# A change to a kernel

A Trainium2 kernel in Tile. Each change is traced through the code before it is run; then its result is given, and at the end why.

## The inputs

From the reference program:

~~~python
D_MODEL = 1024
BATCH = 1
SEQ = 512
DEPTH = 2
GRID_W = 64
CTX_LEN = 256
EPS = 1e-6
F32 = jnp.float32
W_SSM = 256
SSM_GROUP = 16
SSM_GROUPS = W_SSM // SSM_GROUP
SSM_STATE = 64
W_LRU = 256
LRU_BLOCKS = 8
LRU_BLOCK = W_LRU // LRU_BLOCKS
LRU_CONV = 4
LRU_PAD = (2, 1)
LRU_C = 8.0
DA_HEADS = 4
DA_HEAD = 32
DA_VDIM = 2 * DA_HEAD
W_DA = DA_HEADS * DA_VDIM
ROPE_BASE = 10000.0
Q_BLOCK = 128
LAMBDA_INIT_BASE = 0.8
LAMBDA_INIT_AMP = 0.6
LAMBDA_INIT_RATE = 0.3
GLA_HEADS = 4
GLA_DK = 32
GLA_DV = 64
W_GLA = GLA_HEADS * GLA_DV
GLA_RANK = 16
GLA_TAU = 16.0
GLA_CHUNK = 64
N_BRANCH = 4
W_BRANCH = 256
D_FF = 2816
FFN_CONV = 3
FFN_PAD = (1, 1)
IN_TOTAL = sum(s for _, s in IN_LAYOUT)
ALL_PIECES = tuple(n for n, _ in IN_LAYOUT)
CTX_STATE_PIECES = ('ssm_u', 'lru_x', 'da_k', 'da_v', 'gla_k', 'gla_v', 'gla_a')
kernel_name = 'hybrid_gated_s5_rglru_diffattn_gla_dit'
~~~

The reference program's inputs, by name, type and shape:

~~~text
x: float32 [1, 512, 1024]
c: float32 [1, 1024]
ctx: float32 [1, 256, 1024]
c_ctx: float32 [1024]
w_ada: float32 [2, 1024, 6144]
b_ada: float32 [2, 6144]
norm1_g: float32 [2, 1024]
norm2_g: float32 [2, 1024]
w_in: float32 [2, 1024, 6432]
ssm_lam_re: float32 [2, 2, 16, 64]
ssm_lam_im: float32 [2, 2, 16, 64]
ssm_log_step: float32 [2, 2, 16]
ssm_b_re: float32 [2, 2, 16, 64, 16]
ssm_b_im: float32 [2, 2, 16, 64, 16]
ssm_c_re: float32 [2, 2, 16, 16, 64]
ssm_c_im: float32 [2, 2, 16, 16, 64]
ssm_d: float32 [2, 256]
ssm_w_glu: float32 [2, 256, 256]
lru_conv_w: float32 [2, 4, 256]
lru_conv_b: float32 [2, 256]
lru_wr: float32 [2, 2, 8, 32, 32]
lru_br: float32 [2, 2, 256]
lru_wi: float32 [2, 2, 8, 32, 32]
lru_bi: float32 [2, 2, 256]
lru_lam: float32 [2, 2, 256]
da_q_norm: float32 [2, 32]
da_k_norm: float32 [2, 32]
da_lam: float32 [2, 4, 32]
da_out_norm: float32 [2, 64]
gla_wa2: float32 [2, 2, 16, 128]
gla_ba: float32 [2, 2, 128]
gla_out_norm: float32 [2, 64]
w_branch: float32 [2, 4, 256, 1024]
w_out: float32 [2, 1024, 1024]
w_up: float32 [2, 1024, 5632]
ffn_conv_w: float32 [2, 3, 2816]
ffn_conv_b: float32 [2, 2816]
w_down: float32 [2, 2816, 1024]
~~~

## The kernel

This version passes the check below. Parts that the changes do not touch are left out, as marked.

~~~python
import math
from contextlib import ExitStack, nullcontext
import concourse.bass as bass
import concourse.tile as tile
from concourse import mybir
from concourse._compat import with_exitstack
F32 = mybir.dt.float32
F32R = mybir.dt.float32r
I32 = mybir.dt.int32
AF = mybir.ActivationFunctionType
ALU = mybir.AluOpType
AX = mybir.AxisListType
PSUM = bass.MemoryType.PSUM
DRAM = bass.MemoryType.DRAM
P = 128
D = 1024
KT = 8
NLAT = 512
NCTX = 256
T = NLAT + NCTX
DEPTH = 2
DFF = 2816
FT = DFF // P
EPS = 1e-6
LRU_C = 8.0
DA_HEAD = 32
GLA_DK = 32
NCH = T // 8
LN2_HI = 0.693145751953125
LN2_LO = 1.42860676533018e-06
TWO_PI = (6.28125, 0.0019350051879882812, 3.019916e-07)
MAGIC = 12582912.0
MIXER_FIRST = 1000000
PREP_LAST = 2000
DA_AHEAD = 2
EARLY = 6
VEC = (('b_ada', 48), ('norm1', 8), ('norm2', 8), ('ffn_w', 66), ('ffn_b', 22),
       ('lru_cw', 8), ('lru_cb', 2), ('lru_br', 4), ('lru_bi', 4), ('lru_lam', 4),
       ('q_g', 1), ('k_g', 1), ('da_out', 1), ('gla_ba', 2), ('gla_out', 1), ('da_lam', 4),
       ('lam_re', 16), ('lam_im', 16), ('log_step', 16))
VOFF = {}
NV = 0
for _n, _s in VEC:
    VOFF[_n] = (NV, _s)
    NV += _s
ORDER = ('x', 'cT', 'w_ada', 'w_in', 'w_v', 'w_ga', 'w_branch', 'w_out', 'w_up', 'w_down', 'vec',
         's5_b', 's5_c', 's5_d', 'w_glu', 'lru_w', 'gla_wa2', 'consts', 'masks', 'rope', 'cmask')
CONST = (('ident', 128), ('ones', 1), ('bo32', 128), ('bo64', 128), ('eye16', 16), ('sel', 2), ('hm', 4))
COFF = {}
NC = 0
for _n, _s in CONST:
    COFF[_n] = (NC, _s)
    NC += _s
def f32(ap):
    return ap.bitcast(F32)
@with_exitstack
def backbone(ctx, tc, xT, cT, w_ada, w_in, w_v, w_ga, w_branch, w_out, w_up, w_down, vec,
             s5_b, s5_c, s5_d, w_glu, lru_w, gla_wa2, consts, masks, rope, cmask, out, dbg=None):
    nc = tc.nc
    dbg = dbg or {}
    cpool = ctx.enter_context(tc.tile_pool(name="const", bufs=1))
    hp = ctx.enter_context(tc.tile_pool(name="hp", bufs=1))
    wp = ctx.enter_context(tc.tile_pool(name="wp", bufs=3))
    gp_ = ctx.enter_context(tc.tile_pool(name="gp", bufs=25))
    sp = ctx.enter_context(tc.tile_pool(name="sp", bufs=3))
    dp = ctx.enter_context(tc.tile_pool(name="dp", bufs=1, space=DRAM))
    psum = ctx.enter_context(tc.tile_pool(name="psum", bufs=1, space=PSUM))
    def X(name):
        return gp_.tile([P, T], F32, tag="xa", name=name, bufs=8)
    def Y(name, dt=F32):
        return gp_.tile([P, T], dt, tag="y", name=name, bufs=4)
    def Z(name, shape=None, dt=F32):
        return gp_.tile(shape or [P, T], dt, tag="z", name=name, bufs=8)
    def G(name, shape=None, dt=F32):
        return gp_.tile(shape or [P, T], dt, tag="m", name=name, bufs=8)
    def H(name, shape=None, dt=F32):
        return gp_.tile(shape or [P, 512], dt, tag="h", name=name, bufs=6)
    def Q(name, shape=None, dt=F32):
        return gp_.tile(shape or [P, 256], dt, tag="q", name=name, bufs=5)
    def S(name, n, dt=F32, bufs=2):
        return sp.tile([P, n], dt, tag=name, name=name, bufs=bufs)
    def PF(name):
        return psum.tile([P, 512], F32, tag="f", name=name, bufs=3)
    def PS(name):
        return psum.tile([P, 512], F32, tag="s", name=name, bufs=2)
    def P3(name):
        return psum.tile([P, 3, 512], F32, tag="w", name=name, bufs=1)
    def dump(name, ap):
        if name in dbg:
            n = ap.shape[1] if name[1:2] in "hx" or name[0] in "h" else ap.shape[1]
            if "1_" in name and name[0] != "h":
                n = NLAT
            nc.sync.dma_start(dbg[name][:, :n], ap[:, :n])
    c_raw = cpool.tile([P, KT, 2], F32, name="c_raw")
    nc.sync.dma_start(c_raw, cT)
    vt = [cpool.tile([P, NV], F32, name=f"vec{l}") for l in range(DEPTH)]
    for l in range(DEPTH):
        nc.sync.dma_start(vt[l], vec[l])
    cst = cpool.tile([P, NC], F32, name="cst")
    nc.sync.dma_start(cst, consts)
    def C(n):
        o, s = COFF[n]
        return cst[:, o:o + s]
    msk = cpool.tile([P, 2, P], I32, name="msk")
    ident = C('ident')
    epsc = cpool.tile([P, 1], F32, name="epsc")
    nc.vector.memset(epsc, EPS)
    tiny = cpool.tile([P, 1], F32, name="tiny")
    nc.vector.memset(tiny, 1e-30)
    def V(l, name):
        o, n = VOFF[name]
        return vt[l][:, o:o + n]
    cs = cpool.tile([P, KT, 32], F32, name="cs")
    nc.vector.memset(cs, 0.0)
    csig = cpool.tile([P, KT, 2], F32, name="csig")
# ... lines 116 to 118 left out
    for l in range(DEPTH):
        t = cpool.tile([P, 3, 4], F32, name=f"lru_s{l}")
        nc.scalar.activation(t[:, 0, :], V(l, 'lru_lam'), AF.Abs)
        lru_s.append([t[:, i, :] for i in range(3)])
    for l in range(DEPTH):
        nc.scalar.activation(lru_s[l][0], lru_s[l][0], AF.Exp, scale=-1.0)
    for l in range(DEPTH):
        nc.scalar.activation(lru_s[l][0], lru_s[l][0], AF.Ln, bias=1.0)
    for l in range(DEPTH):
        hsc, hbr, hbi = lru_s[l]
        nc.vector.tensor_scalar_min(hbr, V(l, 'lru_lam'), 0.0)
# ... lines 130 to 133 left out
    LAT = (0, NLAT)
    CTX = (NLAT, T)
    last = [None]
    def load_raw(src, nk=KT, cols=P, tag="wraw"):
        t = wp.tile([P, nk, cols], F32, tag=tag, name="wraw", bufs=3)
        last[0] = nc.sync.dma_start(t, src).ins
        return t
    def after():
        return tc.issue_after(last[0])
    def load_split(src, nk=KT, cols=P):
        raw = load_raw(src, nk, cols)
        hi = wp.tile([P, nk, cols], F32R, tag="whi", name="whi", bufs=3)
        lo = wp.tile([P, nk, cols], F32R, tag="wlo", name="wlo", bufs=3)
        nc.scalar.copy(hi, raw)
        nc.vector.tensor_sub(lo, raw, f32(hi))
        return hi, lo
    def split(u, hi, lo, lo_t, hi_t, scale=None, eng=None):
        if scale is None:
            nc.scalar.copy(hi[:, lo_t:hi_t], u[:, lo_t:hi_t])
            nc.vector.tensor_sub(lo[:, lo_t:hi_t], u[:, lo_t:hi_t], f32(hi[:, lo_t:hi_t]))
        else:
            nc.scalar.activation(hi[:, lo_t:hi_t], u[:, lo_t:hi_t], AF.Copy, scale=scale)
            nc.vector.scalar_tensor_tensor(lo[:, lo_t:hi_t], u[:, lo_t:hi_t], scale, f32(hi[:, lo_t:hi_t]),
                                           op0=ALU.mult, op1=ALU.subtract)
    def proj(name, w, act, sg, use, c0=0, cut=None):
        whi, wlo = w
        n = len(act)
        for (a, b) in sg:
            ps = PF(name)
            step = cut or b - a
            for c in range(a, b, step):
                d = c + step
                for k in range(n):
                    hi, lo = act[k]
                    for (wt, x_, st, sp_) in ((whi, hi, k == 0, False), (whi, lo, False, False),
                                              (wlo, hi, False, k == n - 1)):
                        nc.tensor.matmul(ps[:, c - a:d - a], wt[:, k, c0:c0 + P], x_[:, c:d], start=st, stop=sp_)
            use(ps[:, 0:b - a], a, b)
    def proj_all(name, loads, act, parts, use, tail=2):
        n = len(loads)
        ws = {}
        for m in range(n - tail):
            w = load_split(*loads[m])
            proj(name, w, act, parts, lambda ps, a, b: use(m, ps, a, b))
        ws = [load_split(*loads[m]) for m in range(n - tail, n)]
        for pt in parts:
            for i, m in enumerate(range(n - tail, n)):
                proj(name, ws[i], act, [pt], lambda ps, a, b: use(m, ps, a, b))
    def proj_tok(l, which, h, name):
        vt_ = [Z(f"{name}{i}", [P, 3, 256]) for i in range(2)]
        w2 = [load_split(w_v[l, which][:, 4 * i:4 * i + 4, :], nk=4, cols=256) for i in range(2)]
        for tt in range(T // P):
            ps = PF("ps_v" + name)
            for k in range(KT):
                hi, lo = h[k]
                whi, wlo = w2[k // 4]
                for (a, wt, st, sp_) in ((hi, whi, k == 0, False), (lo, whi, False, False), (hi, wlo, False, k == KT - 1)):
                    nc.tensor.matmul(ps[:, 0:256], a[:, tt * P:(tt + 1) * P], wt[:, k % 4, :], start=st, stop=sp_)
            nc.scalar.copy(vt_[tt // 3][:, tt % 3, :], ps[:, 0:256])
        return vt_
    def mmf(name, terms, sg, use):
        for (a, b) in sg:
            ps = PS(name)
            for i, (lhsT, rhs) in enumerate(terms):
                nc.tensor.matmul(ps[:, 0:b - a], lhsT, rhs[:, a:b], start=i == 0, stop=i == len(terms) - 1)
            use(ps[:, 0:b - a], a, b)
    mods = [cpool.tile([P, 48, 2], F32, name=f"mod{l}") for l in range(DEPTH)]
    def ada(l, pairs, first=False):
        mod = mods[l]
        def close(pr, ps, sb, prev):
            if ps is None:
                ps = PF("ps_ac")
            for j in range(2):
                with tc.issue_after(prev) if prev is not None else nullcontext():
                    nc.tensor.matmul(ps[:, 2 * P + 2 * j:2 * P + 2 * j + 2], sb[:, j * P:(j + 1) * P], C('sel'),
                                     start=True, stop=True)
            b0 = pr // KT * 2 * KT + pr % KT
            b = slice(b0, b0 + KT + 1, KT)
            nc.vector.tensor_tensor(mod[:, b, :], ps[:, 2 * P:2 * P + 4].rearrange("p (a b) -> p a b", b=2),
                                    V(l, 'b_ada')[:, b].unsqueeze(2).broadcast_to([P, 2, 2]), op=ALU.add)
        pend = None
        for i, pr in enumerate(pairs):
            ps = PF("ps_ada")
            for j in range(2):
                raw = load_raw(w_ada[l, pr, j], nk=4, cols=2 * P, tag=("wraw", "whi", "wlo")[(2 * i + j) % 3] if first else "wraw")
                for g in range(4):
                    mi = nc.tensor.matmul(ps[32 * g:32 * g + 32, 0:2 * P], cs[:, 4 * j + g, :], raw[:, g, :],
                                          start=j == 0, stop=j == 1, tile_position=(0, 32 * g))
                if j == 0 and first:
                    yield mi.ins
            if first:
                sb = gp_.tile([P, 2 * P], F32, tag="gate", name="adas", bufs=2)
            else:
                sb = S("adas", 2 * P)
            nc.scalar.copy(sb, ps[:, 0:2 * P])
            if first:
                if pend is not None:
                    close(*pend, mi.ins)
                pend = (pr, ps, sb)
                yield mi.ins
            else:
                yield
                close(pr, ps, sb, None)
                yield
        if pend is not None:
            close(*pend, None)
    FIRST = range(KT)
    REST = range(KT, 3 * KT)
    def norm_mod(l, x, g, sh, sc, parts, marks=(None, None)):
        mod = mods[l]
        A = S("modA", 16)
        A3 = A.rearrange("p (k i) -> p k i", i=2)
        for k in range(KT):
            nc.vector.tensor_scalar(A3[:, k, :], mod[:, sc * KT + k, :], 1.0, g[:, k:k + 1], ALU.add, ALU.mult)
        res = []
        for k in range(KT):
            hi = hp.tile([P, T], F32R, tag=f"hh{k}", name="hi")
            lo = hp.tile([P, T], F32R, tag=f"hl{k}", name="lo")
            res.append((hi, lo))
        pn = P3("ps_n")
        acc = None
        for k in range(KT):
            sq = G("sq")
            for (a, b) in parts:
                nc.scalar.activation(sq[:, a:b], x[k][:, a:b], AF.Square)
                if acc is not None:
                    nc.vector.tensor_add(sq[:, a:b], acc[:, a:b], sq[:, a:b])
            acc = sq
            if k == KT - 1:
                warm = S("n_warm", 1)
                nc.scalar.activation(warm, sq[:, 0:1], AF.Sqrt)
        ms, rs, nw = S("n_ms", 6), S("n_rs", 6), S("n_nw", 6)
        pr = {}
        for i, (a, b) in enumerate(parts):
            t0, t1 = a // P, b // P
            pt = pn[:, 0, :] if i == 0 else PS("ps_n")
            for t in range(t0, t1):
                with tc.issue_after(marks[0]) if marks[0] is not None else nullcontext():
                    nc.tensor.matmul(pt[:, t:t + 1], acc[:, t * P:(t + 1) * P], C('ones'), start=True, stop=True)
            mv, rv, nv = ms[:, t0:t1], rs[:, t0:t1], nw[:, t0:t1]
            nc.vector.tensor_scalar(mv, pt[:, t0:t1], 1.0 / D, EPS, ALU.mult, ALU.add)
            nc.scalar.activation(rv, mv, AF.Sqrt)
            nc.vector.reciprocal(rv, rv)
            nc.vector.tensor_mul(nv, rv, rv)
            nc.vector.tensor_mul(nv, nv, mv)
            nc.vector.tensor_scalar(nv, nv, -0.5, 1.5, ALU.mult, ALU.add)
            nc.vector.tensor_mul(rv, rv, nv)
            pb = PS("ps_n") if i else None
            for t in range(t0, t1):
                pr[t] = (pb if i else pn[:, 1 + t // 4, :], (t - t0) % 4 * P)
                with tc.issue_after(marks[1]) if marks[1] is not None else nullcontext():
                    nc.tensor.matmul(pr[t][0][:, pr[t][1]:pr[t][1] + P], rs[:, t:t + 1].broadcast_to([P, P]), ident,
                                     start=True, stop=True)
        for (a, b) in parts:
            cuts = [(max(a, c), min(b, d), i) for i, (c, d) in enumerate((LAT, CTX)) if max(a, c) < min(b, d)]
            for k in range(KT):
                hi, lo = res[k]
                full = G("full")
                for (c, d, i) in cuts:
                    pb, o = pr[c // P]
                    nc.vector.tensor_mul(full[:, c:d], x[k][:, c:d], pb[:, o:o + d - c])
                    nc.scalar.activation(full[:, c:d], full[:, c:d], AF.Identity, scale=A3[:, k, i:i + 1],
                                         bias=mod[:, sh * KT + k, i:i + 1])
                nc.scalar.copy(hi[:, a:b], full[:, a:b])
                nc.vector.tensor_sub(lo[:, a:b], full[:, a:b], f32(hi[:, a:b]))
        return res
    def group_rstd(src, bo, n, sg, name):
        a, b = sg[0][0], sg[-1][1]
        sq = G(name + "sq")
        nc.scalar.activation(sq[:, a:b], src[:, a:b], AF.Square)
        r = G(name + "rs")
        def use(ps, a, b):
            nc.scalar.activation(r[:, a:b], ps, AF.Ln, bias=epsc, scale=1.0 / n)
        mmf(name + "ss", [(bo, sq)], sg, use)
        nc.scalar.activation(r[:, a:b], r[:, a:b], AF.Exp, scale=-0.5)
        return r
# ... lines 310 to 324 left out
    def cmul(o_re, o_im, a_re, a_im, b_re, b_im, t1, t2, neg_im=False):
        tt = nc.vector.tensor_tensor
        tt(t1, a_re, b_re, op=ALU.mult)
        tt(t2, a_im, b_im, op=ALU.mult)
        tt(o_re, t1, t2, op=ALU.subtract)
        tt(t1, a_re, b_im, op=ALU.mult)
        tt(t2, a_im, b_re, op=ALU.mult)
        tt(o_im, t1, t2, op=ALU.add)
    s5w = []
    for l in range(DEPTH):
        s5w.append(dict(
            win=dp.tile([2, 2, P, 8 * P], F32, name=f"s5win{l}"),
            wout=dp.tile([2, 2, P, 8 * P], F32, name=f"s5wout{l}"),
            k=dp.tile([2, P, 240], F32, name=f"s5k{l}"),
            ph=dp.tile([2, 2, P, 8 * NCH], F32, name=f"s5ph{l}"),
            r8=cpool.tile([P, 16], F32, name=f"s5r8{l}")))
    def first():
        return tc.high_priority(offset=MIXER_FIRST)
    def s5_prep(l):
        W = s5w[l]
# ... lines 345 to 367 left out
        pw = sp.tile([P, 2, 9, 16], F32, tag="p_pw", name="p_pw", bufs=1)
# ... lines 369 to 383 left out
        px = sp.tile([P, 2, 2, 16], F32, tag="p_px", name="p_px", bufs=1)
# ... lines 385 to 406 left out
        for d in range(2):
# ... lines 408 to 413 left out
            L = 1
            cur = 0
            while L < NCH:
# ... lines 417 to 422 left out
                if L < NCH:
                    o = 1 - cur
                    s8 = slice(d * 8, d * 8 + 8)
                    cmul(px[:, o, 0, s8], px[:, o, 1, s8], px[:, cur, 0, s8], px[:, cur, 1, s8],
                         px[:, cur, 0, s8], px[:, cur, 1, s8], t1[:, s8], t2[:, s8])
# ... lines 428 to 431 left out
        for hf in range(2):
            kps = []
            for d in range(2):
# ... lines 435 to 455 left out
                def pwb(ri, n, rev):
                    t = pw[:, ri, 0:n, o:o + 4]
                    t = t.rearrange("p k g -> p g k")
                    if rev:
                        t = t[:, :, ::-1]
                    return t
                for g in range(4):
# ... lines 463 to 468 left out
                    v.tensor_tensor(cli[:, g], cr, pi, op=ALU.mult)
                    v.tensor_tensor(u2[:, g], ci, pr, op=ALU.mult)
                    if g % 2:
                        yield
# ... lines 473 to 482 left out
                for g in range(4):
                    for ri, cl in ((0, clr), (1, cli)):
                      with first():
                        nc.tensor.matmul(kp[32 * g:32 * g + 32, 0:P], bd[:, ri, g, :],
                                         cl[:, g, k0:k0 + 8, :].rearrange("p k c -> p (k c)"),
# ... lines 488 to 495 left out
                for ri, bl, sgn in ((0, blr, ALU.subtract), (1, bli, ALU.add)):
                    for g in range(4):
                        pr = pwb(0, 8, d == 0)[:, g].unsqueeze(2).broadcast_to([P, 8, 16])
                        pi = pwb(1, 8, d == 0)[:, g].unsqueeze(2).broadcast_to([P, 8, 16])
                        b0 = bb[:, 0, g].unsqueeze(1).broadcast_to([P, 8, 16])
                        b1 = bb[:, 1, g].unsqueeze(1).broadcast_to([P, 8, 16])
                        v.tensor_tensor(bl[:, g], b0, pr if ri == 0 else pi, op=ALU.mult)
                        v.tensor_tensor(u1[:, g], b1, pi if ri == 0 else pr, op=ALU.mult)
                    v.tensor_tensor(bl, bl, u1, op=sgn)
                    yield
                    pt = P3("ps_bt")[:, 0, :]
                    for g in range(4):
                      with first():
                        nc.tensor.transpose(pt[:, g * P:(g + 1) * P], bl[:, g].rearrange("p k c -> p (k c)"), ident)
                    wt = H("wint")
# ... lines 511 to 519 left out
            mi = v.tensor_add(kt[:, 7, :], f3[:, 0, :], b3[:, 7, :])
            with tc.issue_after(mi.ins):
                v.tensor_tensor(dd, dd, C('eye16'), op=ALU.mult)
            v.tensor_add(kt[:, 7, :], kt[:, 7, :], dd)
            nc.gpsimd.dma_start(W['k'][hf], kt.rearrange("p k c -> p (k c)"))
            yield
    def s5_u(l, h, sg_all):
        ud = dp.tile([2, 8, 16, 8, NCH], F32, name=f"s5u{l}")
        for i in range(2):
            w = load_split(w_in[l, 0 * 2 + i])
            us = Z("us", [P, 8, NCH])
            def use(ps, a, b):
                nc.scalar.copy(us[:, :, a // 8:b // 8], ps.rearrange("p (j s) -> p s j", s=8))
            proj("ps_u", w, h, sg_all, use)
            nc.sync.dma_start(ud[i].rearrange("g c s j -> (g c) (s j)"), us.rearrange("p s j -> p (s j)"))
        return ud
    def s5_mix(l, ud, lat_only):
        W = s5w[l]
        e = NLAT if lat_only else T
        nj = e // 8
        U = [Z(f"U{i}", [P, 8, NCH]) for i in range(2)]
        for i in range(2):
            nc.sync.dma_start(U[i], ud[i].rearrange("g c s j -> (c s) g j"))
        yd = dp.tile([2, 8, 16, 2, 4, NCH], F32, name=f"s5y{l}")
        pieces = [[(slice(1, 33), slice(64, 96)), (slice(33, 96), slice(0, 63))],
                  [(slice(1, 96), slice(95, 0, -1))]]
        outs = [[(slice(0, 64), slice(32, 96)), (slice(64, 96), slice(0, 32))],
                [(slice(0, 96), slice(95, None, -1))]]
        v = nc.vector
        fl = lambda t: t.rearrange("p g n -> p (g n)")
        def pair(name):
            t = G(name, [P, 2, 4, NCH])
            return t, t[:, 0], t[:, 1]
# ... lines 553 to 592 left out
        def readout(hf, hs):
# ... lines 594 to 600 left out
            for g in range(4):
                tt_ = Q("toep", [P, 2, P])
                for g2 in range(2):
                    kv = W['k'][hf, g * 32 + g2 * 16:g * 32 + g2 * 16 + 16, 7 * 16:7 * 16 + P]
                    kv = bass.AP(kv.tensor, kv.offset, [kv.ap[0], (-16, 8), kv.ap[1]])
                    nc.sync.dma_start(tt_[:, g2, :], kv)
                toep.append(tt_)
            py = [PS("ps_y") for _ in range(2)]
            prev = [None, None]
            for g in range(4):
                for g2 in range(2):
                    gi = (hf * 4 + g) * 2 + g2
                    q = slice(64 * g2, 64 * g2 + 64)
                    pv = py[g2][:, g * NCH:(g + 1) * NCH]
                    with (tc.issue_after(prev[g2]) if prev[g2] is not None else nullcontext()):
                        for d in (1, 0):
                            for ri in range(2):
                                nc.tensor.matmul(pv, wo[d * 2 + ri][q, g * P:(g + 1) * P], hs[d][ri][q, g, :],
                                                 start=d == 1 and ri == 0, stop=False)
                        mi = nc.tensor.matmul(pv, toep[g][:, g2, :], U[gi // 8][:, gi % 8, :], start=False, stop=True)
                    prev[g2] = mi.ins
            ysb = G("ysb", [P, 2, 4, NCH])
            for g2 in range(2):
# ... lines 624 to 637 left out
            yf = G("yf", [P, 8, NCH])
            nc.sync.dma_start(yf[:, :, :nj], yd[i].rearrange("t c a g j -> (c a g) t j")[:, :, :nj])
            z = G("s5z")
            nc.scalar.activation(z[:, :e].rearrange("p (j t) -> p t j", t=8), yf[:, :, :nj], AF.Gelu_apprx_tanh)
            zs.append(z)
        wg = H("wglu", [P, 2, 256])
        nc.sync.dma_start(wg, w_glu[l])
        sg = [LAT] if lat_only else [LAT, CTX]
        res = []
        for m in range(2):
            t = G("s5t")
            def use(ps, a, b):
                nc.scalar.activation(t[:, a:b], ps, AF.Tanh, scale=0.5)
            mmf("ps_glu", [(wg[:, k, m * P:(m + 1) * P], zs[k]) for k in range(2)], sg, use)
            v.scalar_tensor_tensor(t[:, :e], t[:, :e], 1.0, zs[m][:, :e], op0=ALU.add, op1=ALU.mult)
            hi, lo = Y("yhi", dt=F32R), Y("ylo", dt=F32R)
            split(t, hi, lo, 0, e, scale=0.5)
            res.append((hi, lo))
            yield
        return res
    def lru_in(l, h, sg_all, sg):
        v = nc.vector
        e = sg[-1][1]
        cw, cb = V(l, 'lru_cw'), V(l, 'lru_cb')
        xcs, gys = [], []
        for i in range(2):
            w = load_split(w_in[l, 2 + i])
            xc = Z("xc")
            def use(ps, a, b):
                nc.scalar.activation(xc[:, a:b], ps, AF.Identity, scale=cw[:, i * 4 + 2:i * 4 + 3], bias=cb[:, i:i + 1])
                for k, off in ((0, -2), (1, -1), (3, 1)):
                    lo_, hi_ = max(a, a - off), min(b, b - off)
                    v.scalar_tensor_tensor(xc[:, lo_:hi_], ps[:, lo_ + off - a:hi_ + off - a],
                                           cw[:, i * 4 + k:i * 4 + k + 1], xc[:, lo_:hi_], op0=ALU.mult, op1=ALU.add)
            proj("ps_lx", w, h, sg_all, use)
            xcs.append(xc)
        for i in range(2):
            w = load_split(w_in[l, 4 + i])
            gy = Z("gy")
            proj("ps_ly", w, h, sg, lambda ps, a, b: nc.scalar.activation(gy[:, a:b], ps, AF.Gelu_apprx_tanh))
            gys.append(gy)
        return xcs, gys
    def lru_mix(l, xcs, gys, lat_only):
        v = nc.vector
        e = NLAT if lat_only else T
        hsc, hbr, hbi = lru_s[l]
        res = []
        for i in range(2):
            hsum = None
            for d in range(2):
                c = d * 2 + i
                wt = sp.tile([P, 2, P], F32, tag="lruw", name="lruw", bufs=2)
                nc.sync.dma_start(wt, lru_w[l, d, i])
                tr, ti, a, th = G("tr"), G("ti"), G("la"), G("lth")
                dst = (tr, ti)
                bb_ = (hbr, hbi)
                for j in range(2):
                    pw_ = PS("ps_ri")
                    nc.tensor.matmul(pw_, wt[:, j, :], xcs[i][:, 0:NLAT], start=True, stop=True)
                    nc.scalar.activation(dst[j][:, 0:NLAT], pw_, AF.Tanh, scale=0.5, bias=bb_[j][:, c:c + 1])
                pw_ = PS("ps_ri")
                for j in range(2):
                    nc.tensor.matmul(pw_[:, j * NCTX:(j + 1) * NCTX], wt[:, j, :], xcs[i][:, NLAT:T], start=True, stop=True)
                for j in range(2):
                    nc.scalar.activation(dst[j][:, NLAT:T], pw_[:, j * NCTX:(j + 1) * NCTX], AF.Tanh, scale=0.5,
                                         bias=bb_[j][:, c:c + 1])
                nc.scalar.activation(th, tr, AF.Tanh, scale=hsc[:, c:c + 1], bias=hsc[:, c:c + 1])
                nc.scalar.activation(a, tr, AF.Exp, scale=hsc[:, c:c + 1], bias=hsc[:, c:c + 1])
                nc.scalar.activation(tr, a, AF.Square)
                v.scalar_tensor_tensor(th, tr, 1.0, th, op0=ALU.add, op1=ALU.mult)
                nc.scalar.activation(th, th, AF.Sqrt, scale=-0.25, bias=tiny)
                v.scalar_tensor_tensor(ti, ti, 1.0, xcs[i], op0=ALU.add, op1=ALU.mult)
                v.tensor_mul(ti, ti, th)
                hh = G("lh")
                if d == 0:
                    v.tensor_tensor_scan(hh[:, NLAT:T], a[:, NLAT:T], ti[:, NLAT:T], 0.0, ALU.mult, ALU.add)
                    v.tensor_tensor_scan(hh[:, 0:NLAT], a[:, 0:NLAT], ti[:, 0:NLAT], hh[:, T - 1:T], ALU.mult, ALU.add)
                    hsum = hh
                else:
                    v.tensor_tensor_scan(hh[:, ::-1], a[:, ::-1], ti[:, ::-1], 0.0, ALU.mult, ALU.add)
                    v.tensor_add(hsum[:, :e], hsum[:, :e], hh[:, :e])
                yield
            v.tensor_mul(hsum[:, :e], hsum[:, :e], gys[i][:, :e])
            hi, lo = Y("yhi", dt=F32R), Y("ylo", dt=F32R)
            split(hsum, hi, lo, 0, e)
            res.append((hi, lo))
            yield
        return res
    def da_qk(l, h, i, sg_all, sg):
        qk = []
        for which, base, s_ in (("q", 6, sg), ("k", 8, sg_all)):
            w = load_split(w_in[l, base + i])
            z = Z("dz" + which)
            proj("ps_" + which, w, h, s_, lambda ps, a, b: nc.scalar.copy(z[:, a:b], ps))
            qk.append(z)
        return qk
    def da_prep(l, i, qk, sg, qgs, rp):
        v = nc.vector
        stk = []
        for which, z, s_, gain in (("q", qk[0], sg, qgs), ("k", qk[1], [LAT, CTX], V(l, 'k_g'))):
# ... lines 738 to 748 left out
            dd = dp.tile([4, 2, 32, T], F32, name=f"dstk{l}{i}{which}")
# ... lines 750 to 753 left out
    def da_stack(stk, hh, sg):
# ... lines 755 to 769 left out
        return res
    def da_mix(l, qks, vt_, lat_only):
        v = nc.vector
        e = NLAT if lat_only else T
        sg = [LAT] if lat_only else [LAT, CTX]
        lam_init = 0.8 - 0.6 * math.exp(-0.3 * l)
        lp = V(l, 'da_lam')
        pr = S("d_pr", 2)
        v.tensor_mul(pr[:32], lp[:32].rearrange("p (a b) -> p a b", b=2)[:, :, 0],
                     lp[:32].rearrange("p (a b) -> p a b", b=2)[:, :, 1])
        pl = PS("ps_lam")
        nc.tensor.matmul(pl[:, 0:2], C('ones')[:32].broadcast_to([32, P]), pr[:32], start=True, stop=True)
        le = S("d_le", 2)
        nc.scalar.copy(le, pl[:, 0:2])
# ... lines 784 to 822 left out
        def values(hd, qt, k0, l2, ps_):
# ... lines 824 to 830 left out
            for (t0, t1) in (((0, 4), (4, 6)) if k0 == 0 else ((4, 6),)):
# ... lines 832 to 836 left out
                for kt in range(t0, t1):
                    wT[kt] = w_[:, (kt - t0) * P:(kt - t0 + 1) * P]
            rows = slice(64 * (hd % 2), 64 * (hd % 2) + 64)
            po = PS("ps_o")
            for kt in range(k0 // P, 6):
# ... lines 842 to 845 left out
        def finish():
            nonlocal o
            if pend[0][1] == 0 and pend[0][0] % 2 == 0:
                o = G("do")
            values(*pend[0])
            if pend[0][1] == e // P - 1 and pend[0][0] % 2 == 1:
                res.append(da_out(l, o, og, e, sg))
            del pend[0]
# ... lines 854 to 863 left out
    def da_out(l, o, og, e, sg):
        r = group_rstd(o, C('bo64'), 64, sg, "do")
        nc.vector.scalar_tensor_tensor(o[:, :e], o[:, :e], og, r[:, :e], op0=ALU.mult, op1=ALU.mult)
        hi, lo = Y("yhi", dt=F32R), Y("ylo", dt=F32R)
        split(o, hi, lo, 0, e)
        return hi, lo
    def gla_in(l, h, sg_all, sg):
        e = sg[-1][1]
        ga = Z("ga")
        w = load_raw(w_ga[l], cols=32)
        for (a, b) in sg_all:
            ps = PF("ps_ga")
            for k in range(KT):
                hi, lo = h[k]
                g = k % 4
                q = slice(32 * g, 32 * g + 32)
                for x_, st, sp_ in ((hi, k < 4, False), (lo, False, k >= 4)):
                    nc.tensor.matmul(ps[q, 0:b - a], w[:, k, :], f32(x_)[:, a:b], start=st, stop=sp_, tile_position=(0, 32 * g))
            nc.scalar.copy(ga[:, a:b], ps[:, 0:b - a])
        w = load_split(w_in[l, 12])
        q = Z("gq")
        proj("ps_gq", w, h, sg, lambda ps, a, b: nc.scalar.activation(q[:, a:b], ps, AF.Copy, scale=GLA_DK ** -0.5))
        w = load_split(w_in[l, 13])
        k = Z("gk")
        proj("ps_gk", w, h, sg_all, lambda ps, a, b: nc.scalar.copy(k[:, a:b], ps))
        vt_ = proj_tok(l, 1, h, "gv")
        sgs = []
        for i in range(2):
            w = load_split(w_in[l, 16 + i])
            t = Z("gsg")
            def use(ps, a, b):
                nc.scalar.activation(t[:, a:b], ps, AF.Tanh, scale=0.5)
                nc.vector.scalar_tensor_tensor(t[:, a:b], t[:, a:b], 1.0, ps, op0=ALU.add, op1=ALU.mult)
            proj("ps_gg", w, h, sg, use)
            sgs.append(t)
        return ga, q, k, vt_, sgs
    def gla_mix(l, ga, q, k, vt_, sgs, lat_only):
        v = nc.vector
        e = NLAT if lat_only else T
        sg = [LAT] if lat_only else [LAT, CTX]
        wa = Q("g_wa", [P, 2, P])
# ... lines 905 to 912 left out
            def use(ps, a, b):
                nc.scalar.activation(t[:, a:b], ps, AF.Abs, bias=ba[:, d:d + 1])
                v.tensor_scalar(m[:, a:b], ps, ba[:, d:d + 1], 0.0, ALU.add, ALU.min)
# ... lines 916 to 965 left out
        def scores(tt):
            As = []
            for d in range(2):
# ... lines 969 to 975 left out
                A = H("gA")
# ... lines 977 to 990 left out
        def values(tt, A, sb_):
            po = PS("ps_go")
            prev = None
            for pr_ in range(2):
                for cc in range(2):
                    oc = pr_ * P + cc * 64
                    c = tt * 2 + cc
                    with (tc.issue_after(prev) if prev is not None else nullcontext()):
                        for d in range(2):
                            nc.tensor.matmul(po[:, oc:oc + 64],
                                             sb_[d][:, cc, 2 * pr_:2 * pr_ + 2, :].rearrange("p h v -> p (h v)"),
                                             dirs[d][0][:, c * 64:c * 64 + 64], start=d == 0, stop=False)
                        for hh in range(2):
                            h = 2 * pr_ + hh
                            mi = nc.tensor.matmul(po[64 * hh:64 * hh + 64, oc:oc + 64],
                                                  vt_[tt // 3][:, tt % 3, 64 * h:64 * h + 64],
                                                  A[:, h * P + cc * 64:h * P + cc * 64 + 64], start=False, stop=True)
                    prev = mi.ins
            for i in range(2):
                nc.scalar.copy(o[i][:, tt * P:(tt + 1) * P], po[:, i * P:(i + 1) * P])
        pend = None
        for tt in range(e // P):
            nxt = scores(tt)
            if pend is not None:
                values(*pend)
            pend = nxt
            yield
        values(*pend)
# ... lines 1019 to 1027 left out
        return res
    def drain(gen):
        while True:
            try:
                next(gen)
            except StopIteration as s:
                return s.value
    def chain(*gens):
        for g in gens:
            yield from g
    def zipgen(main, fill, n):
        for _ in main:
            for _ in range(n):
                next(fill, None)
            yield
    def weave(main, fill, n=1, flush=True):
        val = None
        while True:
            try:
                next(main)
            except StopIteration as st:
                val = st.value
                break
            for _ in range(n):
                next(fill, None)
        if flush:
            for _ in fill:
                pass
        return val
    def gate(l, b, m, h, sg, t):
        w = load_split(w_in[l, 18 + b * 8 + m])
        proj("ps_g", w, h, sg, lambda ps, a, b: nc.scalar.activation(t[:, a:b], ps, AF.Tanh, scale=0.5))
        return t
    def merge_branch(l, b, h, y, acc, sg, first, gates=()):
        v = nc.vector
        wb = None
        for m in range(KT):
# ... lines 1065 to 1068 left out
            else:
                t = gate(l, b, m, h, sg, gp_.tile([P, T], F32, tag="gate", name="gate", bufs=2))
            if first:
                acc.append(X("acc"))
            def use(ps, a, b):
                dst = acc[m] if first else t
                v.scalar_tensor_tensor(dst[:, a:b], t[:, a:b], 1.0, ps, op0=ALU.add, op1=ALU.mult)
                if not first:
                    v.tensor_add(acc[m][:, a:b], acc[m][:, a:b], t[:, a:b])
            proj("ps_p", wb, y, sg, use, c0=(m % 4) * P)
            yield
    def out_proj(l, acc, x, sg, parts):
        e = sg[-1][1]
        hs = []
        for k in range(KT):
            hi = hp.tile([P, T], F32R, tag=f"hh{k}", name="hi")
            lo = hp.tile([P, T], F32R, tag=f"hl{k}", name="lo")
            split(acc[k], hi, lo, 0, e, scale=0.5)
            hs.append((hi, lo))
        def use(m, ps, a, b):
            i = 0 if a < NLAT else 1
            nc.vector.scalar_tensor_tensor(x[m][:, a:b], ps, mods[l][:, 2 * KT + m, i:i + 1], x[m][:, a:b],
                                           op0=ALU.mult, op1=ALU.add)
        proj_all("ps_wo", [(w_out[l, m],) for m in range(KT)], hs, parts, use)
    def ffn(l, h, x, sg, side):
        e = sg[-1][1]
        v = nc.vector
        groups = [(0, 6), (6, 12), (12, 17), (17, 22)]
        cw, cb = V(l, 'ffn_w'), V(l, 'ffn_b')
        for (f0, f1) in groups:
            us = []
            for f in range(f0, f1):
                wg = load_split(w_up[l, f, 1])
                y = Y("fy")
                def use(ps, a, b):
                    n = b - a
                    nc.scalar.activation(y[:, a:b], ps, AF.Identity, scale=cw[:, f * 3 + 1:f * 3 + 2], bias=cb[:, f:f + 1])
                    v.scalar_tensor_tensor(y[:, a + 1:b], ps[:, 0:n - 1], cw[:, f * 3:f * 3 + 1],
                                           y[:, a + 1:b], op0=ALU.mult, op1=ALU.add)
                    v.scalar_tensor_tensor(y[:, a:b - 1], ps[:, 1:n], cw[:, f * 3 + 2:f * 3 + 3],
                                           y[:, a:b - 1], op0=ALU.mult, op1=ALU.add)
                proj("ps_fg", wg, h, sg, use, cut=256 if f == 0 else None)
                nc.scalar.activation(y[:, :e], y[:, :e], AF.Gelu_apprx_tanh)
                wa = load_split(w_up[l, f, 0])
                proj("ps_fa", wa, h, sg, lambda ps, a, b: v.tensor_mul(y[:, a:b], ps, y[:, a:b]))
                hi, lo = Z("uhi", dt=F32R), G("ulo", dt=F32R)
                split(y, hi, lo, 0, e)
                us.append((hi, lo))
                side()
            def use(m, ps, a, b):
                i = 0 if a < NLAT else 1
                v.scalar_tensor_tensor(x[m][:, a:b], ps, mods[l][:, 5 * KT + m, i:i + 1], x[m][:, a:b],
                                       op0=ALU.mult, op1=ALU.add)
            proj_all("ps_fd", [(w_down[l, m][:, f0:f1, :], f1 - f0) for m in range(KT)], us, sg, use,
                     2 if f1 == FT else 0)
    def mixer(gen):
        with tc.high_priority(offset=MIXER_FIRST):
            return drain(gen)
    x = [X(f"x{k}") for k in range(KT)]
    for k in range(KT):
        nc.sync.dma_start(x[k], xT[k])
    nc.sync.dma_start(msk, masks)
    prep = s5_prep(0)
    next(prep)
    marks = list(ada(0, FIRST, True))
    sg_all = [LAT, CTX]
    for l in range(DEPTH):
        lat_only = l == DEPTH - 1
        sg = [LAT] if lat_only else sg_all
        if l == 0:
            h = norm_mod(l, x, V(l, 'norm1'), 0, 1, [(0, T)], (marks[3], marks[5]))
        else:
            with first():
                h = norm_mod(l, x, V(l, 'norm1'), 0, 1, sg_all)
        for k in range(KT):
            dump(f"h{l}_{k}", f32(h[k][0]))
        if l == 0:
            xd = xT
        else:
            xd = dp.tile([KT, P, T], F32, name="x_spill")
            for k in range(KT):
                nc.gpsimd.dma_start(xd[k][:, :NLAT], x[k][:, :NLAT])
        if l == 0:
            with tc.high_priority(offset=-PREP_LAST):
                drain(prep)
        rest = ada(l, REST)
        acc = []
        li = lru_in(l, h, sg_all, sg)
        yl = mixer(lru_mix(l, *li, lat_only))
        ud = s5_u(l, h, sg_all)
        gi = gla_in(l, h, sg_all, sg)
        yg = mixer(gla_mix(l, *gi, lat_only))
        ys = mixer(s5_mix(l, ud, lat_only))
        drain(zipgen(merge_branch(l, 1, h, yl, acc, sg, True), rest, 1))
        qk0 = da_qk(l, h, 0, sg_all, sg)
        dv = proj_tok(l, 0, h, "dv")
        qk1 = da_qk(l, h, 1, sg_all, sg)
        yd_ = mixer(da_mix(l, (qk0, qk1), dv, lat_only))
        drain(zipgen(merge_branch(l, 3, h, yg, acc, sg, False), rest, 1))
        drain(zipgen(merge_branch(l, 0, h, ys, acc, sg, False), rest, 1))
        early = [gate(l, 2, m, h, sg, H("gate")) for m in range(EARLY if lat_only else 0)]
        drain(zipgen(merge_branch(l, 2, h, yd_, acc, sg, False, early), rest, 1))
        drain(rest)
        for nm, yy in (("yb", yl), ("yd", yg), ("yc", yd_), ("ya", ys)):
            for i in range(2):
                dump(f"{nm}{l}_{i}", f32(yy[i][0]))
        e = sg[-1][1]
        x = [X(f"x{k}") for k in range(KT)]
        with after():
            for k in range(KT):
                nc.sync.dma_start(x[k][:, :e], xd[k][:, :e])
        parts = [(0, 256), (256, NLAT)] if lat_only else sg_all
        out_proj(l, acc, x, sg, parts)
        for k in range(KT):
            dump(f"xm{l}_{k}", x[k])
        with first():
            h = norm_mod(l, x, V(l, 'norm2'), 3, 4, parts)
        if l + 1 < DEPTH:
            nxt = ada(l + 1, FIRST)
            side = lambda: next(nxt, None)
            with tc.high_priority(offset=-PREP_LAST):
                drain(s5_prep(l + 1))
        else:
            side = lambda: None
        ffn(l, h, x, sg, side)
        for k in range(KT):
            dump(f"xo{l}_{k}", x[k])
    for k in range(KT):
        nc.sync.dma_start(out[k], x[k][:, :NLAT])
OUT_SHAPE = (KT, P, NLAT)
def constants():
    import numpy as np
    f = np.float32
    c = {}
    c['ident'] = np.eye(P, dtype=f)
    c['ones'] = np.ones((P, 1), f)
    i = np.arange(P)
    c['bo32'] = (i[:, None] // 32 == i[None] // 32).astype(f)
    c['bo64'] = (i[:, None] // 64 == i[None] // 64).astype(f)
    row = np.repeat(np.arange(NLAT // 64), 64).astype(f)
    col = np.tile(np.arange(64), NLAT // 64).astype(f)
    inv = (1.0 / (10000.0 ** (np.arange(0, 16, 2, dtype=f) / f(16)))).astype(f)
    dd = i % 32
    ang = np.where((dd < 16)[:, None], row[None] * inv[dd % 8][:, None], col[None] * inv[dd % 8][:, None]).astype(f)
    cosn = np.cos(ang).astype(f)
    sinn = (np.sin(ang) * np.where(dd % 16 < 8, -1.0, 1.0)[:, None]).astype(f)
    t = np.arange(T)
    cm = np.broadcast_to((t % 64 != 0).astype(f), (P, T))
    c['eye16'] = (i[:, None] % 16 == np.arange(16)[None]).astype(f)
    c['sel'] = (i[:, None] % 32 == np.arange(2)[None]).astype(f)
    c['hm'] = (i[:, None] // 32 == np.arange(4)[None]).astype(f)
    cc = np.concatenate([c[n] for n, _ in CONST], axis=1)
    j, q = i[:, None], i[None]
    same = j // 64 == q // 64
    m = np.stack([same & (j <= q), same & (j >= q)], axis=1).astype(np.int32)
    return cc, m, np.stack([cosn, sinn]), cm
def pack(inp):
    import numpy as np
    g = {k: np.asarray(v) for k, v in inp.items()}
    L = DEPTH
    A = {}
    tok = np.concatenate([g['x'][0], g['ctx'][0]], axis=0)
    A['xT'] = tok.T.reshape(KT, P, T)
    A['cT'] = np.stack([g['c'][0], g['c_ctx']], axis=-1).reshape(KT, P, 2).transpose(1, 0, 2)
    def blk(w, cols=P):
        _, K, Cc = w.shape
        return w.reshape(L, K // P, P, Cc // cols, cols).transpose(0, 3, 2, 1, 4)
    A['w_ada'] = g['w_ada'].reshape(L, 2, 4, P, 3, 2, KT, P).transpose(0, 4, 6, 1, 3, 2, 5, 7).reshape(L, 24, 2, P, 4, 2 * P)
    wi = g['w_in']
    f = np.arange(256).reshape(2, 8, 16)
    py = f.reshape(2, 4, 2, 16).transpose(0, 3, 2, 1).reshape(-1)
    A['w_in'] = blk(np.concatenate([wi[:, :, :2304], wi[:, :, 2336:]], axis=2))
    A['w_v'] = np.stack([blk(wi[:, :, 1280:1536], 256)[:, 0], blk(wi[:, :, 1792:2048], 256)[:, 0]], axis=1)
    A['w_ga'] = blk(wi[:, :, 2304:2336], 32)[:, 0]
    wb = g['w_branch'].copy()
    wb[:, 0] = wb[:, 0][:, py]
    A['w_branch'] = wb.reshape(L, 4, 2, P, 2, 512).transpose(0, 1, 4, 3, 2, 5)
    A['w_out'] = blk(g['w_out'])
    A['w_up'] = g['w_up'].reshape(L, KT, P, 2, FT, P).transpose(0, 4, 3, 2, 1, 5)
    A['w_down'] = blk(g['w_down'])
    def fm(v):
        return v.reshape(L, -1, P).transpose(0, 2, 1)
    def rep(v):
        return np.tile(v, (1, P // v.shape[1]))[:, :, None]
    def s5v(v):
        return v.reshape(L, 2, 8, P).transpose(0, 3, 1, 2).reshape(L, P, 16)
    lam4 = np.zeros((L, P, 4), np.float32)
    lam4[:, :32] = g['da_lam'].transpose(0, 2, 1)
    parts = {
        'b_ada': fm(g['b_ada']), 'norm1': fm(g['norm1_g']), 'norm2': fm(g['norm2_g']),
        'ffn_w': g['ffn_conv_w'].transpose(0, 2, 1).reshape(L, FT, P, 3).transpose(0, 2, 1, 3).reshape(L, P, 66),
        'ffn_b': fm(g['ffn_conv_b']),
        'lru_cw': g['lru_conv_w'].transpose(0, 2, 1).reshape(L, 2, P, 4).transpose(0, 2, 1, 3).reshape(L, P, 8),
        'lru_cb': fm(g['lru_conv_b']), 'lru_br': fm(g['lru_br'].reshape(L, -1)),
        'lru_bi': fm(g['lru_bi'].reshape(L, -1)), 'lru_lam': fm(g['lru_lam'].reshape(L, -1)),
        'q_g': rep(g['da_q_norm']), 'k_g': rep(g['da_k_norm']), 'da_out': rep(g['da_out_norm']),
        'gla_ba': g['gla_ba'].transpose(0, 2, 1), 'gla_out': rep(g['gla_out_norm']), 'da_lam': lam4,
# ... lines 1266 to 1269 left out
    def s5m(re, im):
        z = np.stack([re, im], axis=2)
        z = z.reshape(L, 2, 2, 2, 4, 2, 64, 16)
        return z.transpose(0, 1, 3, 5, 6, 2, 4, 7).reshape(L, 2, 2, P, 2, 4, 16)
    A['s5_b'] = s5m(g['ssm_b_re'], g['ssm_b_im'])
    A['s5_c'] = s5m(g['ssm_c_re'].transpose(0, 1, 2, 4, 3), g['ssm_c_im'].transpose(0, 1, 2, 4, 3))
    d = g['ssm_d'].reshape(L, 8, 2, 1, 16)
    A['s5_d'] = np.broadcast_to(d, (L, 8, 2, 16, 16)).reshape(L, 2, P, 16).transpose(0, 2, 1, 3)
    A['w_glu'] = g['ssm_w_glu'][:, py][:, :, py].reshape(L, 2, P, 256).transpose(0, 2, 1, 3)
    lw = np.zeros((L, 2, 2, P, 2, P), np.float32)
    for t, nm in enumerate(('lru_wr', 'lru_wi')):
# ... lines 1281 to 1283 left out
    A['lru_w'] = lw
    wa = np.zeros((L, 32, 2, P), np.float32)
    for dd in range(2):
        wa[:, 16 * dd:16 * dd + 16, dd] = g['gla_wa2'][:, dd]
    A['gla_wa2'] = np.tile(wa, (1, 4, 1, 1))
    A['consts'], A['masks'], A['rope'], A['cmask'] = constants()
    return {k: np.ascontiguousarray(v) for k, v in A.items()}
def kernel(**inputs):
# ... lines 1292 to 1299 left out
    for name, a in packed.items():
        arrays[f"in_{name}_dram"] = a
        args.append(nc.dram_tensor(f"in_{name}_dram", a.shape, _mybir.dt.from_np(a.dtype), kind="ExternalInput").ap())
    o = nc.dram_tensor("out_0_dram", OUT_SHAPE, F32, kind="ExternalOutput").ap()
    with _tile.TileContext(nc, schedule_with_timeline_sim=True) as tc:
        backbone(tc, *args, o)
    r = _run(nc, [arrays], core_ids=[0])
    got = r.results[0]["out_0_dram"]
    return _np.ascontiguousarray(got.reshape(D, NLAT).T).reshape(1, NLAT, D)
~~~

## The check

Each version is built for the chip and then run in the instruction-level simulator with its race detector on. The run must end, and the outputs must be finite and agree with the reference within bounds. A version can fail by a data race, a semaphore race, a deadlock, NaN or inf, wrong values, a read of memory that it has not written, or a refusal by the build. The simulator fills memory that was never written with NaN and refuses most reads of bytes that still belong to an earlier tile. Tile gives a tile its slot at its first write; tiles of one tag take their slots in the order in which the code first writes them, while other ready work may be reordered; a deadlock over slots is found when the kernel is built.

## Change 1, to the kernel above

~~~diff
--- before.py
+++ after.py
@@ -34,10 +34,14 @@
 PREP_LAST = 2000
 DA_AHEAD = 2
 EARLY = 6
+FILL1 = 0
+FILL2 = 1
 VEC = (('b_ada', 48), ('norm1', 8), ('norm2', 8), ('ffn_w', 66), ('ffn_b', 22),
        ('lru_cw', 8), ('lru_cb', 2), ('lru_br', 4), ('lru_bi', 4), ('lru_lam', 4),
        ('q_g', 1), ('k_g', 1), ('da_out', 1), ('gla_ba', 2), ('gla_out', 1), ('da_lam', 4),
        ('lam_re', 16), ('lam_im', 16), ('log_step', 16))
+PAIRS = ([(k, KT + k) for k in range(KT)] + [(2 * KT + k, 2 * KT + k + 1) for k in range(0, KT, 2)]
+         + [(3 * KT + k, 4 * KT + k) for k in range(KT)] + [(5 * KT + k, 5 * KT + k + 1) for k in range(0, KT, 2)])
 VOFF = {}
 NV = 0
 for _n, _s in VEC:
@@ -207,8 +211,8 @@
                 with tc.issue_after(prev) if prev is not None else nullcontext():
                     nc.tensor.matmul(ps[:, 2 * P + 2 * j:2 * P + 2 * j + 2], sb[:, j * P:(j + 1) * P], C('sel'),
                                      start=True, stop=True)
-            b0 = pr // KT * 2 * KT + pr % KT
-            b = slice(b0, b0 + KT + 1, KT)
+            b0, b1 = PAIRS[pr]
+            b = slice(b0, b1 + 1, b1 - b0)
             nc.vector.tensor_tensor(mod[:, b, :], ps[:, 2 * P:2 * P + 4].rearrange("p (a b) -> p a b", b=2),
                                     V(l, 'b_ada')[:, b].unsqueeze(2).broadcast_to([P, 2, 2]), op=ALU.add)
         pend = None
@@ -238,7 +242,8 @@
         if pend is not None:
             close(*pend, None)
     FIRST = range(KT)
-    REST = range(KT, 3 * KT)
+    REST = range(KT, 20)
+    LAST = range(20, 24)
     def norm_mod(l, x, g, sh, sc, parts, marks=(None, None)):
         mod = mods[l]
         A = S("modA", 16)
@@ -1153,6 +1158,9 @@
                 drain(prep)
         rest = ada(l, REST)
         acc = []
+        if l > 0:
+            for _ in range(FILL1):
+                next(rest)
         li = lru_in(l, h, sg_all, sg)
         yl = mixer(lru_mix(l, *li, lat_only))
         ud = s5_u(l, h, sg_all)
@@ -1183,14 +1191,14 @@
             dump(f"xm{l}_{k}", x[k])
         with first():
             h = norm_mod(l, x, V(l, 'norm2'), 3, 4, parts)
+        nxt = chain(ada(l, LAST), *([ada(l + 1, FIRST)] if l + 1 < DEPTH else []))
+        for _ in range(FILL2):
+            next(nxt)
         if l + 1 < DEPTH:
-            nxt = ada(l + 1, FIRST)
-            side = lambda: next(nxt, None)
             with tc.high_priority(offset=-PREP_LAST):
                 drain(s5_prep(l + 1))
-        else:
-            side = lambda: None
-        ffn(l, h, x, sg, side)
+        ffn(l, h, x, sg, lambda: next(nxt, None))
+        drain(nxt)
         for k in range(KT):
             dump(f"xo{l}_{k}", x[k])
     for k in range(KT):
@@ -1233,7 +1241,8 @@
     def blk(w, cols=P):
         _, K, Cc = w.shape
         return w.reshape(L, K // P, P, Cc // cols, cols).transpose(0, 3, 2, 1, 4)
-    A['w_ada'] = g['w_ada'].reshape(L, 2, 4, P, 3, 2, KT, P).transpose(0, 4, 6, 1, 3, 2, 5, 7).reshape(L, 24, 2, P, 4, 2 * P)
+    wa = g['w_ada'].reshape(L, 2, 4, P, 6 * KT, P)[:, :, :, :, np.array(PAIRS).reshape(-1)].reshape(L, 2, 4, P, 24, 2, P)
+    A['w_ada'] = wa.transpose(0, 4, 1, 3, 2, 5, 6).reshape(L, 24, 2, P, 4, 2 * P)
     wi = g['w_in']
     f = np.arange(256).reshape(2, 8, 16)
     py = f.reshape(2, 4, 2, 16).transpose(0, 3, 2, 1).reshape(-1)
~~~

### Trace

1. The diff in order.
 - FILL1 = 0 and FILL2 = 1 are new constants.
 - PAIRS lists 24 column pairs of the modulation vector.
 - `close` takes its columns of `mod` ([P, 48, 2]) from PAIRS.
 - REST becomes pairs 8..19 and LAST becomes 20..23.
 - A FILL1 loop is added before `lru_in`.
 - `nxt` becomes a chain of `ada(l, LAST)` and, for l = 0, `ada(1, FIRST)`. FILL2 steps are taken before the FFN, each `side` call takes one more, and the rest is drained after `ffn`.
 - `pack` reorders the columns of `w_ada`.
 - Tags touched: "f" (PSUM, 3 slots), "adas" (2 slots), "wraw" (3 slots). No shape of an SBUF tile changes.

2. PAIRS and the slice. Entries 0..7 are (k, 8+k), 8..11 are (16,17), (18,19), (20,21), (22,23), 12..19 are (24+k, 32+k), and 20..23 are (40,41), (42,43), (44,45), (46,47). That is 8+4+8+4 = 24, and the pairs cover all 48 columns once. For pair 0, `slice(b0, b1 + 1, b1 - b0)` is slice(0, 9, 8), columns 0 and 8. For pair 8 it is slice(16, 18, 1), columns 16 and 17. For pair 23 it is slice(46, 48, 1), columns 46 and 47. Each gives two columns, so the [P, 2, 2] operands of the add still match, with one PSUM input on VectorE and an fp32 SBUF output.

3. Does `pack` send the right weights? The last axis of `w_ada`, 6144 columns, becomes (48, 128), and is indexed with 48 entries to (24, 2, 128). The array (L, 2, 4, P, 24, 2, P) under transpose (0, 4, 1, 3, 2, 5, 6) becomes (L, 24, 2, P, 4, 2, P), reshaped to [L, 24, 2, P, 4, 256]. The load `w_ada[l, pr, j]` therefore keeps its [P, 4, 256] shape, with the first 128 columns for b0 and the last 128 for b1. The local name `wa` is reassigned by `wa = np.zeros(...)` only after the array has been stored. The bias `V(l, 'b_ada')[:, b]` uses the same slice. Weights, bias and destination agree.

4. REST against its readers. Without `first`, `ada` yields twice a pair: once after `nc.scalar.copy(sb, ps[:, 0:2 * P])`, once after `close(pr, ps, sb, None)`. Twelve pairs need 24 steps. Four `merge_branch` passes offer at most 8 each, and `drain(rest)` finishes whatever remains in any case. So columns 16..39 are written in program order before `out_proj` reads `2 * KT + m` and before `norm_mod(..., 3, 4, parts)` reads 24..39. The FILL1 loop runs zero times. This place closes.

5. FIRST for layer 1. `drain(nxt)` after `ffn` exhausts the chain, so columns 0..15 of `mods[1]` are all written before layer 1's `norm_mod`. For l = 0 the chain has 8 + 16 = 24 yielding steps; FILL2 and 22 `side` calls take 23, and `drain` takes the remainder.

6. LAST against its reader. Are columns 40..47 all written before the first read? The reader in `ffn` is `mods[l][:, 5 * KT + m, i:i + 1]`, used as a per-partition scalar in `v.scalar_tensor_tensor` for every m in 0..7, thus columns 40..47. It runs at the end of each of `groups = [(0, 6), (6, 12), (12, 17), (17, 22)]`, so first after f = 0..5. Only the f loop calls `side()`; neither `proj_all` nor `use` does.

7. The steps by hand, at l = 0:
 - FILL2, step 1: pair 20 is multiplied and copied to `sb`.
 - f = 0, step 2: `close` of pair 20 writes columns 40, 41.
 - f = 1, step 3: pair 21 is opened.
 - f = 2, step 4: columns 42, 43 are written.
 - f = 3, step 5: pair 22 is opened.
 - f = 4, step 6: columns 44, 45 are written.
 - f = 5, step 7: pair 23 is multiplied and copied, then the generator yields before its `close`.
 - `proj_all` for group (0, 6) with tail 0: m = 0..5 read columns 40..45, all written. m = 6 reads column 46, m = 7 reads column 47. Neither has been written.
 - f = 6, step 8: `close` of pair 23 writes columns 46, 47, after those reads.

 Four pairs need eight steps, and seven come before the first read.

8. Could another writer fill columns 46 and 47 of `mods[0]` earlier? The tile is `cpool.tile([P, 48, 2], F32, name=f"mod{l}")`, a tile of its own in a one-buffer pool, and the printed lines show no memset of it. `close` is its only printed writer. REST stops at pair 19 where the old REST ran to 23, so the early writing of these columns went with that hunk.

9. Could the scheduler move the write ahead of the read? Dependencies are drawn from program order. The read at m = 6 is traced before the write, so the write is ordered behind the read rather than in front of it. No schedule mends it, and this is not a race, because the two accesses are ordered in the wrong direction.

10. What the read delivers. The bytes belong to `mod0` and were never written, so the simulator holds NaN there. The scalar multiplies the `ps_fd` result and the sum lands in `x[6]` and `x[7]`. Both would carry NaN onward, into `sq` and all of layer 1, if the run went on past the read. Layer 1 repeats the same count of seven.

11. Slots while pair 23 stays open. Its `ps` holds one "f" slot and its `sb` one "adas" slot through the group's `proj_all`. Two "f" slots remain free for the `ps_fd` tiles, each released after `use`. Nothing in `proj_all` depends on pair 23's `close`, so no wait cycle follows. Its `raw` buffers are released after its matmuls.

12. Weighing. The operands are legal, `pack` is consistent, and REST and FIRST are complete before use. The fault certain on every schedule is the read of columns 46 and 47 of `mods[0]` by the down-projection of the first FFN group, one step ahead of their writer. It is met in layer 0. The forecast is a failed check through a read of never-written memory, with NaN as its visible consequence.

Verdict before the run: it reads memory that it has not written, or goes out of bounds (chance of passing: 3 in 100).

### Result

The version read memory that it had not written, or went out of bounds.

~~~text
RuntimeError: Attempt to read data for sbuf tensor mod0_111 (id: 17) accessed memory that's uninitialized
~~~

## Trying a fix

Steps 6 to 8 found this: the message's `mod0_111` is `mods[0]`, whose columns 46 and 47 the first `proj_all` reads before the close of pair 23. Eight steps must precede that read; six `side` calls are fixed, so `FILL2` has to supply two.

~~~diff
--- before.py
+++ after.py
@@ -36,5 +36,5 @@
 EARLY = 6
 FILL1 = 0
-FILL2 = 1
+FILL2 = 2
 VEC = (('b_ada', 48), ('norm1', 8), ('norm2', 8), ('ffn_w', 66), ('ffn_b', 22),
        ('lru_cw', 8), ('lru_cb', 2), ('lru_br', 4), ('lru_bi', 4), ('lru_lam', 4),
~~~

Two steps before `ffn` and six `side` calls close pairs 20 to 23 in both layers before the first down-projection. At l = 0 the chain's 24 yielding steps equal 2 + 22, and `drain` then ends it. Pair 20 now closes before `s5_prep(1)`, so no "f" or "adas" tile stays open across it or across the first `proj_all`. The remaining risk is a second fault in the reordered slots or in left-out lines, which seems small. Chance of passing: 93 in 100.

The patched version passed the check.

The run confirms that no read of unwritten memory remains and that the outputs agree with the reference; the patched version was not run on a chip. The patch cures the fault: pair 23's `close` is traced before the first group's reads. It gives up no part of the change; each step of `nxt` after the first is merely traced one place earlier. The printed code shows no other place to mend.

## Why change 1 failed

Tile draws dependencies in program order, so a write traced after a read cannot feed it. That an unwritten read fails is the check's own rule.

Before the change, REST ran through pair 23 and `drain(rest)` ended it ahead of `out_proj`, so every column that the FFN reads was written whatever the number of `side` calls.

A chip would be harmed too: the code would scale the first group's down-projection into `x[6]` and `x[7]` by leftover SBUF bytes. Not run.

The trace in hindsight. Step 7 decided it with its count of eight steps needed and seven taken. Steps 8 and 9 support it: the tile has no other printed writer, and the two accesses are ordered, so it is no race. The recounts in steps 2, 4 and 5 hold as well. The failing run settles that layer 0's tile is the one met, but names no columns; the patched version, which only moves steps of `nxt` earlier so that eight precede the first read, passed, which bears out the count. Layer 1's equal count of seven was not reached in the failing run, and the NaN spread in step 10 was not run. The decisive count rested on no left-out line.

To carry over. When a change moves a producer into a generator stepped from a loop, count its yields against the steps taken before the first consumer, including the half-finished last item; a later drain does not help a read already traced.
